# A change to a kernel

A Trainium2 kernel in Tile for eight cores. Each change is traced through the code before it is run; then its result is given, and at the end why.

## The inputs

From the reference program:

~~~python
D_MODEL = 1024
BATCH = 1
SEQ = 1024
DEPTH = 2
GRID_W = 64
CTX_LEN = 256
N_BRANCH = 4
BRANCH_W = 256
EPS = 1e-6
ROPE_BASE = 10000.0
BLOCK = 128
NEG_INF = -1e30
POOL_WINDOWS = (2, 4, 8, 16)
POOL_GROUP = BRANCH_W // len(POOL_WINDOWS)
MLA_HEADS = 4
MLA_NOPE = 64
MLA_ROPE = 32
MLA_V = 64
MLA_Q_RANK = 192
MLA_KV_RANK = 128
DIFF_HEADS = 4
DIFF_QK = 32
DIFF_V = 2 * DIFF_QK
SWA_HEADS = 4
SWA_KV_HEADS = 2
SWA_HEAD = 64
SWA_WINDOW = 128
SPLITS = (
    ('pool_in', BRANCH_W),
    ('mla_cq', MLA_Q_RANK),
    ('mla_ckv', MLA_KV_RANK),
    ('mla_kr', MLA_ROPE),
    ('diff_q', DIFF_HEADS * 2 * DIFF_QK),
    ('diff_k', DIFF_HEADS * 2 * DIFF_QK),
    ('diff_v', DIFF_HEADS * DIFF_V),
    ('swa_q', SWA_HEADS * SWA_HEAD),
    ('swa_k', SWA_KV_HEADS * SWA_HEAD),
    ('swa_v', SWA_KV_HEADS * SWA_HEAD),
    ('gates', N_BRANCH * BRANCH_W),
    ('merge', N_BRANCH * D_MODEL),
)
IN_COLS = sum(w for _, w in SPLITS)
_drawn_inputs = setup_float32
def setup_float32(seed: int = 0) -> dict:
    key = jax.random.key(0)
    ks = jax.random.split(key, 24)
    L = DEPTH
    def nrm(k, shape, s):
        return jax.random.normal(k, shape, jnp.float32) * s
    return {
        'x': nrm(ks[0], (BATCH, SEQ, D_MODEL), 1.0),
        'c': nrm(ks[1], (BATCH, D_MODEL), 1.0),
        'ctx': nrm(ks[2], (BATCH, CTX_LEN, D_MODEL), 1.0),
        'c_ctx': nrm(ks[3], (D_MODEL,), 1.0),
        'w_mod': nrm(ks[4], (L, D_MODEL, 3 * D_MODEL), 0.5 * D_MODEL ** -0.5),
        'b_mod': nrm(ks[5], (L, 3 * D_MODEL), 0.01),
        'g_pre': 1.0 + nrm(ks[6], (L, D_MODEL), 0.05),
        'g_post': 1.0 + nrm(ks[7], (L, D_MODEL), 0.05),
        'w_in': nrm(ks[8], (L, D_MODEL, IN_COLS), D_MODEL ** -0.5),
        'w_pool': nrm(ks[9], (L, len(POOL_WINDOWS), POOL_GROUP, POOL_GROUP), POOL_GROUP ** -0.5),
        's_pool': 1.0 + nrm(ks[10], (L, BRANCH_W), 0.05),
        'g_cq': 1.0 + nrm(ks[11], (L, MLA_Q_RANK), 0.05),
        'w_uq': nrm(ks[12], (L, MLA_Q_RANK, MLA_HEADS * (MLA_NOPE + MLA_ROPE)), MLA_Q_RANK ** -0.5),
        'g_ckv': 1.0 + nrm(ks[13], (L, MLA_KV_RANK), 0.05),
        'w_uk': nrm(ks[14], (L, MLA_KV_RANK, MLA_HEADS * MLA_NOPE), MLA_KV_RANK ** -0.5),
        'w_uv': nrm(ks[15], (L, MLA_KV_RANK, MLA_HEADS * MLA_V), MLA_KV_RANK ** -0.5),
        'lam_q1': nrm(ks[16], (L, DIFF_QK), 0.1),
        'lam_k1': nrm(ks[17], (L, DIFF_QK), 0.1),
        'lam_q2': nrm(ks[18], (L, DIFF_QK), 0.1),
        'lam_k2': nrm(ks[19], (L, DIFF_QK), 0.1),
        'g_diff': 1.0 + nrm(ks[20], (L, DIFF_V), 0.05),
        'sink': nrm(ks[21], (L, SWA_HEADS), 0.5),
        'w_br': nrm(ks[22], (L, N_BRANCH, BRANCH_W, D_MODEL), BRANCH_W ** -0.5),
        'w_out': nrm(ks[23], (L, D_MODEL, D_MODEL), D_MODEL ** -0.5),
    }
def setup_float32(seed=0):
    import zlib
    import numpy as np
    out = dict(_drawn_inputs(seed))
    spreads = {}
    factors = {'b_mod': 3.038,
     'g_post': 2.801,
     's_pool': 3.756,
     'g_cq': 8.0,
     'g_ckv': 8.0,
     'lam_q1': 4.642,
     'lam_q2': 5.247,
     'lam_k2': 5.109,
     'g_diff': 4.497,
     'sink': 64.0}
    for name, (base, spread) in spreads.items():
        noise = np.random.default_rng([zlib.crc32(name.encode()), seed]).standard_normal(out[name].shape)
        drawn = base * np.exp(spread * noise) if base else spread * noise
        out[name] = __import__('jax').numpy.asarray(drawn.astype(out[name].dtype))
    for name, factor in factors.items():
        out[name] = (out[name] * factor).astype(out[name].dtype)
    return out
def setup_inputs():
    return {k: jnp.asarray(v).astype(jnp.bfloat16) for k, v in setup_float32(0).items()}
~~~

## The kernel

This version passes the check below. Parts that the changes do not touch are left out, as marked.

~~~python
import math
import numpy as np
import ml_dtypes
import concourse.bass as bass
from concourse import mybir
A = mybir.ActivationFunctionType
O = mybir.AluOpType
X = mybir.AxisListType.X
BF = mybir.dt.bfloat16
HF = mybir.dt.float16
F32 = mybir.dt.float32
AXES = ("core_a", "core_b", "hbm")
GRP = [list(range(8))]
EPS = 1e-6
NEG = -1e30
def input_shard_spec():
    return {
        "x": (None, AXES, None),
        "ctx": (None, AXES, None),
        "w_mod": (None, None, AXES),
        "b_mod": (None, AXES),
        "w_br": (None, None, None, AXES),
    }
def _rot(dim, total, lo=0):
    m = np.zeros((128, 128), np.float32)
    h = dim // 2
    for base in range(lo, total, dim):
        for i in range(h):
            m[base + i + h, base + i] = -1.0
            m[base + i, base + i + h] = 1.0
    return m
def _rope(tok, dim):
    n = dim // 4
    inv = np.exp(-math.log(10000.0) * np.arange(n, dtype=np.float32) / n).astype(np.float32)
    row = (tok // 64).astype(np.float32)
    col = (tok % 64).astype(np.float32)
    ang = np.concatenate([row[:, None] * inv, col[:, None] * inv], axis=-1)
    return np.cos(ang), np.sin(ang)
def _common():
    bs = np.zeros((128, 128), np.float32)
    for p in range(128):
        for q in range(128):
            bs[p, q] = 1.0 if p % 32 == q % 32 else 0.0
    return np.concatenate([np.eye(128, dtype=np.float32), _rot(32, 128), _rot(64, 128), _rot(32, 96, 64), bs], axis=1)
def _rope_tables():
    out = np.zeros((8, 128, 6, 160), np.float32)
    kr = np.zeros((8, 128, 2, 32), np.float32)
    for c in range(8):
        tok = c * 128 + np.arange(128)
        for ti, (dim, total, lo) in enumerate(((32, 128, 0), (64, 128, 0), (32, 96, 64))):
            cs, sn = _rope(tok, dim)
            cT = np.ones((128, 160), np.float32)
            sT = np.zeros((128, 160), np.float32)
            for p in range(lo, total):
                j = (p - lo) % dim % (dim // 2)
                cT[p, :128] = cs[:, j]
                sT[p, :128] = sn[:, j]
            out[c, :, 2 * ti] = cT
            out[c, :, 2 * ti + 1] = sT
        cs, sn = _rope(tok, 32)
        kr[c, :, 0] = np.concatenate([cs, cs], axis=1)
        kr[c, :, 1] = np.concatenate([-sn, sn], axis=1)
    return out.reshape(8, 128, 960), kr.reshape(8, 128, 64)
def _pool_band(n, w):
    b = np.zeros((n, n), np.float32)
    for t in range(n):
        lo = min(max(t - w // 2, 0), n)
        hi = min(max(t - w // 2 + w, 0), n)
        b[lo:hi, t] = 1.0 / (hi - lo)
        b[t, t] -= 1.0
    return b
POOL_IDX = {(0, 0): 0, (0, 1): 1, (3, 2): 2, (3, 3): 3, (3, 4): 4, (7, 6): 5, (7, 7): 6}
def _pool_mask_tables():
    out = np.zeros((8, 128, 11 * 64 + 128 + 512), np.float32)
    for c in range(8):
        g, par = c // 2, c % 2
        w = (2, 4, 8, 16)[g]
        bl = _pool_band(1024, w)
        bc = _pool_band(256, w)
        tb = np.zeros((128, 11, 64), np.float32)
        for (b, bp), i in POOL_IDX.items():
            o = b * 128 + par * 64
            tb[:, i] = bl[bp * 128:(bp + 1) * 128, o:o + 64]
        for j in range(2):
            cols = np.concatenate([np.arange(16) + r * 32 + par * 16 for r in range(4 * j, 4 * j + 4)])
            for jp in range(2):
                tb[:, 7 + 2 * j + jp] = bc[jp * 128:(jp + 1) * 128][:, cols]
        out[c, :, :704] = tb.reshape(128, 704)
        j = np.arange(128)[:, None]
        t = np.arange(64)[None, :] + par * 64
        left = np.where(j <= t, 0.0, NEG)
        right = np.where(j >= t, 0.0, NEG)
        out[c, :, 704:768] = left
        out[c, :, 768:832] = right
        mq = np.full((128, 4, 128), NEG, np.float32)
        mq[0:64, 0] = right.T
        mq[0:64, 1] = 0.0
        mq[0:64, 2] = left.T
        mq[64:128, 1] = right.T
        mq[64:128, 2] = 0.0
        mq[64:128, 3] = left.T
        out[c, :, 832:] = mq.reshape(128, 512)
    return out
def _bc(ap, axis, n):
    ap = ap.unsqueeze(axis)
    shape = list(ap.shape)
    shape[axis] = n
    return ap.broadcast_to(shape)
def kernel(tc, ins, outs):
    nc = tc.nc
    with (
        nc.allow_low_precision(reason="bf16 operands, fp32 accumulation"),
        tc.sbuf_pool(name="sb", bufs=1) as sb,
        tc.psum_pool(name="ps", bufs=1) as pp,
    ):
        _body(tc, nc, ins, outs[0], sb, pp)
def _body(tc, nc, ins, out, sb, pp):
    PE, V, S, G, Q = nc.tensor, nc.vector, nc.scalar, nc.gpsimd, nc.sync
    pid = nc.partition_id()
    gid = pid // 2
    par = pid % 2
    def T(shape, dt, name, bufs=None, tag=None):
        return sb.tile(shape, dt, name=name, tag=tag or name, bufs=bufs or 1)
    def P1(dt=F32, shape=(128, 512)):
        return pp.tile(list(shape), dt, name="b1", tag="b1", bufs=4)
    def P2():
        return pp.tile([128, 2, 512], F32, name="b2", tag="b2", bufs=2)
    hfa = lambda a: np.ascontiguousarray(a).astype(np.float16)
    bfa = lambda a: np.ascontiguousarray(a).astype(ml_dtypes.bfloat16)
    rope_np, kr_np = _rope_tables()
    d_com = nc.inline_tensor(hfa(_common()[:, 0:512]), name="tcommon")
    d_idb = nc.inline_tensor(bfa(np.eye(128)), name="tidb")
    d_rope = nc.inline_tensor(hfa(rope_np), name="trope")
    d_kr = nc.inline_tensor(np.ascontiguousarray(kr_np), name="tkr")
    pm_np = _pool_mask_tables()
    d_pt = nc.inline_tensor(hfa(pm_np[:, :, 0:704]), name="tpool")
    d_mk = nc.inline_tensor(bfa(pm_np[:, :, 704:1344]), name="tmask")
    d_bs = nc.inline_tensor(np.ascontiguousarray(_common()[:, 512:640]), name="tbs")
    VR = T([48, 128], BF, "VR")
    identB = T([128, 128], BF, "identB")
    Q.dma_start(out=VR[0:8, :], in_=ins["c"][0, :].rearrange("(k p) -> k p", p=128))
    S.dma_start(out=VR[8:16, :], in_=ins["c_ctx"][:].rearrange("(k p) -> k p", p=128))
    Q.dma_start(out=VR[16:22, :], in_=ins["b_mod"][:, :].rearrange("l (k p) -> (l k) p", p=128))
    S.dma_start(out=VR[22:38, :], in_=ins["g_pre"][:, :].rearrange("l (k p) -> (l k) p", p=128))
    Q.dma_start(out=identB[:], in_=d_idb[:, :])
    xb = T([128, 1024], BF, "xb", tag="xn")
    xcb = T([128, 256], BF, "xcb")
    S.dma_start(out=xb[:], in_=ins["x"][0])
    for j in range(4):
        S.dma_start(out=xcb[32 * j:32 * j + 32, :], in_=ins["ctx"][0][:, 256 * j:256 * j + 256])
    def ld(dst, src, dep=None, eng=None):
        if dep is not None:
            idx = (slice(0, 1),) + (0,) * (len(dst.shape) - 2) + (slice(0, 1),)
            (eng or V).tensor_copy(dst[idx], dep)
        Q.dma_start(out=dst, in_=src)
    def rstd(dst, ms):
        G.tensor_scalar(ms, ms, EPS, None, O.add)
        G.tensor_tensor(dst, ms, mhalf[:, 0:dst.shape[1]], O.pow)
    def warm(n, rhs):
        pw = P1()
        for _ in range(n):
            PE.matmul(pw[:] if len(rhs.shape) == 2 else pw[:].rearrange("p (a b) -> p a b", b=rhs.shape[2]), ident, rhs, start=True, stop=True)
    def load_wmod(l, tag, size, dep=None):
        w_ = T([128, size], BF, "wmod%d" % l, tag=tag)[:, 0:3072].rearrange("p (k c) -> p k c", k=8)
        ld(w_, ins["w_mod"][l].rearrange("(k p) c -> p k c", p=128), dep)
        return w_
    wmod0 = load_wmod(0, "hA", 10240)
    com = T([128, 512], HF, "com")
    S.dma_start(out=com[:], in_=d_com[:, :])
    ident = com[:, 0:128]
    pmD, pmS, pmM = com[:, 128:256], com[:, 256:384], com[:, 384:512]
    bsf = T([128, 128], F32, "bsf")
    S.dma_start(out=bsf[:], in_=d_bs[:, :])
    vecT = T([128, 48], F32, "vecT")
    pv = P1(BF, (128, 1024))
    PE.transpose(pv[:, 0:38], VR[0:38, :], identB[0:38, 0:38])
    V.tensor_copy(vecT[:, 0:38], pv[:, 0:38])
    tnh = T([128, 16], F32, "tnh")
    cs = T([128, 2, 8], HF, "cs")
    S.activation(tnh[:], vecT[:, 0:16], A.Tanh, scale=0.5)
    V.scalar_tensor_tensor(cs[:].rearrange("p v k -> p (v k)"), tnh[:], 1.0, vecT[:, 0:16], O.add, O.mult)
    def fence(tile_ap, dep, eng=None):
        (eng or V).tensor_copy(tile_ap, dep)
    mods, scls, gatebs = [None, None], [None, None], [None, None]
    def gather(dst, src, pat):
        with tc.collective(replica_groups=GRP, shared_outs=[dst], sems=1) as cc:
            (r,) = cc.sems
            inc = cc.remote_dma_broadcast_einops(dst, src, remote_sem=r, repeat=pat)
            cc.wait_inc(r, inc, acquire=[dst])
    def a2a(dst, src, pat="R p S f -> S p R f"):
        with tc.collective(replica_groups=GRP, shared_outs=[dst], sems=1) as cc:
            (r,) = cc.sems
            inc = cc.remote_dma_broadcast_einops(dst, src, remote_sem=r, rearrange=pat)
            cc.wait_inc(r, inc, acquire=[dst])
    def modulation(l, wmod):
        pm = P1()
        for b in range(3):
            for k in range(8):
                PE.matmul(pm[:, 2 * b:2 * b + 2], wmod[:, k, 128 * b:128 * b + 128], cs[:, :, k], start=(k == 0), stop=(k == 7))
        modT = T([128, 3, 2], F32, "modT")
        V.scalar_tensor_tensor(modT[:], pm[:, 0:6].rearrange("p (a v) -> p a v", v=2), 0.5, _bc(vecT[:, 16 + 3 * l:19 + 3 * l], 2, 2), O.mult, O.add)
        modA = T([128, 8, 6], F32, "modA%d" % l)
        gather(modA[:], modT[:].rearrange("p a v -> p (a v)"), "R p f -> S p R f")
        md = modA[:].rearrange("p r (b v) -> p (r b) v", v=2)
        scl = T([128, 2, 8], F32, "scl%d" % l)
        gb = T([128, 2, 8], HF, "gateb%d" % l)
# ... lines 207 to 221 left out
    PS = T([128, 8, 256], HF, "PS")
# ... lines 223 to 228 left out
    Q.dma_start(out=rope[:].rearrange("p a b -> p (a b)"), in_=d_rope[bass.ds(pid, 1)].rearrange("a p f -> (a p) f"))
    krt = T([128, 2, 32], F32, "krt")
    Q.dma_start(out=krt[:].rearrange("p a b -> p (a b)"), in_=d_kr[bass.ds(pid, 1)].rearrange("a p f -> (a p) f"))
# ... lines 232 to 247 left out
        S.dma_start(out=VR[42:44, :], in_=ins["g_ckv"][:, :])
        S.dma_start(out=VR[44:46, 64:128], in_=ins["g_diff"][:, :])
        S.dma_start(out=VR[46:48, 64:128], in_=ins["s_pool"][:, bass.ds(gid * 64, 64)])
# ... lines 251 to 274 left out
    XS = {"X1": 4160, "X2": 4160, "X3": 1920}
    def XT(name, tag, dt=HF):
        return T([128, XS[tag]], dt, name, tag=tag)[:]
    def load_wq(l, part, dep=None, mid=None, eng=None):
        W = ins["w_in"][l].rearrange("(k p) c -> p k c", p=128)
# ... lines 280 to 306 left out
    def load_small(l, dep=None):
        W = ins["w_in"][l].rearrange("(k p) c -> p k c", p=128)
        wuq = T([128, 2, 384], BF, "wuq")
        ld(wuq[:, 0], ins["w_uq"][l, 0:128], dep)
        ld(wuq[0:64, 1], ins["w_uq"][l, 128:192], dep)
        wuk = T([128, 256], BF, "wuk")
        wuv = T([128, 256], BF, "wuv")
        ld(wuk[:], ins["w_uk"][l], dep)
        ld(wuv[:], ins["w_uv"][l], dep)
        return wuq, wuk, wuv
    def load_gate(l, dep=None):
        W = ins["w_in"][l].rearrange("(k p) c -> p k c", p=128)
        wg = T([128, 8, 4, 64], BF, "wg")
        for i, r in enumerate((1, 2, 3, 0)):
            ld(wg[:, :, i], W[:, :, bass.ds(gid * 64 + (1888 + 256 * r), 64)], dep)
        wp = T([64, 64], BF, "wp")
        ld(wp[:], ins["w_pool"][l, bass.ds(gid, 1)].rearrange("a c d -> (a c) d"), dep)
        return wg, wp
    def load_merge(l, dep=None):
        W = ins["w_in"][l].rearrange("(k p) c -> p k c", p=128)
        wm = T([128, 8, 4, 128], BF, "wm")
        for r in range(4):
            if dep is not None:
                fence(wm[0:1, 0, r, 0:1], dep)
            Q.dma_start(out=wm[:, :, r], in_=W[:, :, bass.ds(pid * 128 + (2912 + 1024 * r), 128)])
        return wm
    def load_wo(l, dep=None):
        wos = []
        for hf in range(2):
            w_ = T([128, 4096 + 64 * hf], BF, "wo%d" % hf, tag="wo" if hf == 0 else "Y2")[:, 0:4096].rearrange("p (k c) -> p k c", k=8)
            if dep is not None:
                fence(w_[0:1, 0, 0:1], dep)
            Q.dma_start(out=w_, in_=ins["w_out"][l].rearrange("(k p) c -> p k c", p=128)[:, :, 512 * hf:512 * hf + 512])
            wos.append(w_)
        return wos
# ... lines 342 to 355 left out
    for l in range(2):
# ... lines 357 to 362 left out
        def wq(k, a, b):
            for lo, hi, t_, o_ in wqs[l]:
                if lo <= a and b <= hi:
                    return t_[:, k, o_ + a - lo:o_ + b - lo]
            raise ValueError((a, b))
# ... lines 368 to 390 left out
        for k in range(8):
            src = pt2[k % 2][:, 64 * k - 64 * (k % 2):64 * k - 64 * (k % 2) + 128]
            if k % 2:
                S.activation(hT[:, k, 0:128], src, A.Identity, scale=scl[:, 0, k:k + 1], bias=mod[:, k, 0:1])
            else:
                V.tensor_scalar(hT[:, k, 0:128], src, scl[:, 0, k:k + 1], mod[:, k, 0:1], O.mult, O.add)
        ptc = P1(HF, (128, 1024))
        tmpc = T([128, 2, 4, 32], F32, "tmpc")
        for c in range(2):
            PE.transpose(ptc[:, 128 * c:128 * c + 128], xnc[:, 128 * c:128 * c + 128], ident)
        for c in range(2):
            sc_c = scl[:, 1].rearrange("p (j c) -> p j c", c=2)[:, :, c]
            sh_c = mod[:, 0:8, 1].rearrange("p (j c) -> p j c", c=2)[:, :, c]
            V.tensor_tensor(tmpc[:, c], ptc[:, 128 * c:128 * c + 128].rearrange("p (j t) -> p j t", j=4), _bc(sc_c, 2, 32), O.mult)
            dst = hT[:].rearrange("p (j c) t -> p j c t", c=2)
            V.tensor_tensor(dst[:, :, c, 128:160], tmpc[:, c], _bc(sh_c, 2, 32), O.add)
        hC = T([128, 8, 4, 32], HF, "hC")
        V.tensor_copy(hC[:], _bc(hT[:, :, 128:160], 2, 4))
        def gather_h():
            hA = T([128, 10240], HF, "hA")[:].rearrange("p (r f) -> p r f", r=8)
            gather(hA, hT[:].rearrange("p k t -> p (k t)"), "R p f -> S p R f")
            return hA.rearrange("p r (k t) -> p r k t", k=8)
        hAv = gather_h()
# ... lines 414 to 442 left out
        def tmain(cols):
            ps = P1()
            for b, c0 in enumerate(cols):
                for k in range(8):
                    PE.matmul(ps[:, 160 * b:160 * b + 160], wq(k, c0, c0 + 128), hT[:, k, :], start=(k == 0), stop=(k == 7))
            return ps
        def trope(cols, pmat, ti, ps):
            n = len(cols)
            za = T([128, 2, 160], HF, "za", 2)
            zs = T([128, 2, 160], HF, "zs", 2)
            cv = _bc(rope[:, 2 * ti], 1, n)
            sv = _bc(rope[:, 2 * ti + 1], 1, n)
            V.tensor_tensor(za[:, 0:n], ps[:, 0:160 * n].rearrange("p (b t) -> p b t", b=n), cv, O.mult)
            V.tensor_tensor(zs[:, 0:n], ps[:, 0:160 * n].rearrange("p (b t) -> p b t", b=n), sv, O.mult)
            p2 = P2()[:, 0]
            PE.matmul(p2[:, 0:160 * n], ident, za[:, 0:n].rearrange("p b t -> p (b t)"), start=True, stop=False)
            PE.matmul(p2[:, 0:160 * n], pmat, zs[:, 0:n].rearrange("p b t -> p (b t)"), start=False, stop=True)
            return p2[:, 0:160 * n].rearrange("p (b t) -> p b t", b=n)
# ... lines 461 to 510 left out
        for h in range(4):
            dst = pq[0:96, h // 2, 160 * (h % 2):160 * (h % 2) + 160]
            for c in range(2):
                kk = 128 if c == 0 else 64
                PE.matmul(dst, wuq[0:kk, c, 96 * h:96 * h + 96], cqT[0:kk, c, :], start=(c == 0), stop=(c == 1))
        zq = T([128, 2, 320], HF, "zq")
        S.copy(zq[0:96], pq[0:96, :, 0:320])
# ... lines 518 to 573 left out
        NQ = 8 * nq
# ... lines 575 to 591 left out
        NT = 1280 if first else 1024
        mgt = []
        msegs = [(0, 512), (512, 1024)] + ([(1024, 1280)] if first else [])
        def mpieces():
            yield from vpieces()
            yield from gpieces()
            mgt.append(T([128, 5120], HF, "mg")[:, 0:4 * NT].rearrange("p (r n) -> p r n", r=4))
            mg = mgt[0]
# ... lines 600 to 609 left out
        def fill(n=1):
            for _ in range(n):
                next(mgen, None)
# ... lines 613 to 619 left out
        NS = (0, 0, 1, 1)
# ... lines 621 to 624 left out
        def qlat(t, i0, i1):
            lo, hi, c = types[t][1], types[t][2], types[t][6]
            return Qc[lo:hi, c, 64 * i0:64 * i1]
        def qctx(t):
            lo, hi, c = types[t][1], types[t][2], types[t][6]
            return Qc[lo:hi, c, 512:640]
        def klat(t, r0, r1):
            K, lo, hi, o = types[t][:4]
            if r1 == r0 + 1:
                return K[lo:hi, r0, o + 80:o + 208]
            return K[lo:hi, r0:r1, o + 80:o + 208]
        def kctx(t, r0, r1):
            lo, hi, c = types[t][1], types[t][2], types[t][6]
            return Kc[lo:hi, c, 32 * r0:32 * r1]
        def negmax_rows(ts):
            n = NS[types[ts[0]][5]]
            pn = P1()
            for i in range(4):
                PE.matmul(pn[:, 128 * i:128 * i + 128], nmT[:, n, i], ident, start=True, stop=True)
            for j, t in enumerate(ts):
                hi, ci = types[t][2], types[t][6]
                (S.copy if j == 0 else V.tensor_copy)(Qc[hi - 1:hi, ci, 0:512], pn[hi - 1:hi, :])
        def kchunk(t, c):
            return klat(t, 4 * c, 4 * c + 4) if c < 2 else kctx(t, 0, 8)
# ... lines 649 to 703 left out
        def maxctx(ts):
# ... lines 705 to 711 left out
            for t in ts:
                K, lo, hi, o, sc, ti, ci = types[t]
                col = hi - 1
                src = pmc[:, slot[t] // 256:slot[t] // 256 + 1]
                if t == "s":
                    V.tensor_scalar(nmT[:, NS[ti], 4, col:col + 1], src, 1.0 / 64, nsink[:, l:l + 1], O.mult, O.min)
                else:
                    V.tensor_scalar(nmT[:, NS[ti], 4, col:col + 1], src, 1.0 / 64, None, O.mult)
            pn = P1()
            for n in sorted({NS[types[t][5]] for t in ts}):
# ... lines 722 to 728 left out
        def vlat(t, r):
            return vr[0][:, r, voff[t]:voff[t] + 65]
        def vctx(t, j):
            return Vc[:, j, voff[t]:voff[t] + 65]
# ... lines 733 to 779 left out
            def blk(ps, off, b):
                lo, hi = max(0, b - 1), min(7, b + 1)
                c0 = off + 64 * (lo - b + 1)
                c1 = off + 64 * (hi - b + 2)
                PE.matmul(ps[:, c0:c1], klat(t, b, b + 1), qlat(t, lo, hi + 1), start=True, stop=False, skip_group_check=True)
                if b > 0:
                    PE.matmul(ps[:, off:off + 64], identB[:], mL, start=False, stop=(b == 7), skip_group_check=True)
                if b < 7:
                    PE.matmul(ps[:, off + 128:off + 192], identB[:], mR, start=False, stop=True, skip_group_check=True)
# ... lines 789 to 819 left out
        YA = T([128, 5, 128], HF, "YA")
        YB = T([128, 5, 64], HF, "YB")
        rcp = T([128, 4, 5], F32, "rcp")
        yg = T([128, 1280], HF, "yg")[:, 0:2 * NQ].rearrange("p (a n) -> p a n", a=2)
        gva = gvq[:, l:l + 1]
        gvb = gvq[:, 2 + l:3 + l]
        def gate_out(rows, pair, src, gvec):
            s = slice(*rows)
            V.scalar_tensor_tensor(yg[s, pair], src[s, 0:NQ], gvec[s], gt[s, pair], O.mult, O.mult)
        def run(g):
            for _ in g:
                fill(1)
        for n, _ in enumerate(maxgen_d()):
            fill(1)
        if first:
            modulation(1, wmod1)
            maxctx(["d0", "s", "d1"])
        wos = load_wo(l, hAv[0:1, 0, 0, 0:1])
        gm = maxgen("m")
        pd0, pd1 = probs_d(gm)
        for _ in gm:
            fill(1)
        if first:
            maxctx(["m"])
        Vc = T([128, 2, 260], HF, "Vc")
        Vrq = vr[0].rearrange("p (j q) f -> p j q f", q=4)
        for q in range(4):
            V.tensor_copy(Vc[32 * q:32 * q + 32], Vrq[32 * q:32 * q + 32, :, q, 260:520])
        o0 = pvmul("d0", *pd0)
        V.reciprocal(rcp[:, 0, 0:nqt], o0[:, 0:nqt, 64])
        t0 = T([128, 5, 64], F32, "t0")
        V.tensor_tensor(t0[:, 0:nqt], o0[:, 0:nqt, 0:64], _bc(rcp[:, 0, 0:nqt], 2, 64), O.mult)
        def ub(b):
            return vr[0][:, b, 195:259]
        pl_sb = T([64, 640], HF, "plsb")
        pp_ = P2()
        ppf = pp_[:].rearrange("p b f -> p (b f)")
        for b in range(8):
            src = [bp for bp in (b - 1, b, b + 1) if 0 <= bp < 8]
            bb = b if b in (0, 7) else 3
            for n, bp in enumerate(src):
                PE.matmul(ppf[0:64, 64 * b:64 * b + 64], ub(bp), ptab[:, POOL_IDX[(bb, bb + bp - b)]], start=(n == 0), stop=(n == len(src) - 1))
        if first:
            for j in range(2):
                for jp in range(2):
                    PE.matmul(ppf[0:64, 512 + 64 * j:576 + 64 * j], Vc[:, jp, 195:259], ptab[:, 7 + 2 * j + jp], start=(jp == 0), stop=(jp == 1))
        npl = 640 if first else 512
        V.tensor_copy(pl_sb[:, 0:npl], ppf[0:64, 0:npl])
        pw = P2()
        pwf = pw[:].rearrange("p b f -> p (b f)")
        PE.matmul(pwf[64:128, 0:512], wp[:], pl_sb[:, 0:512], start=True, stop=True)
        if first:
            PE.matmul(pwf[64:128, 512:640], wp[:], pl_sb[:, 512:640], start=True, stop=True)
        gate_out((64, 128), 1, pwf, gvb)
        if first:
            wg, wp = load_gate(1)
        o1 = pvmul("d1", *pd1)
        V.reciprocal(rcp[:, 1, 0:nqt], o1[:, 0:nqt, 64])
        V.tensor_scalar(rcp[:, 1, 0:nqt], rcp[:, 1, 0:nqt], nlam[:, l:l + 1], None, O.mult)
        t1 = T([128, 5, 64], F32, "t1")
        V.tensor_tensor(t1[:, 0:nqt], o1[:, 0:nqt, 0:64], _bc(rcp[:, 1, 0:nqt], 2, 64), O.mult)
        V.tensor_tensor(t0[:, 0:nqt], t0[:, 0:nqt], t1[:, 0:nqt], O.add)
        V.tensor_tensor(t1[:, 0:nqt], t0[:, 0:nqt], t0[:, 0:nqt], O.mult)
        dss = T([128, 5], F32, "dss")
        drs = T([128, 5], F32, "drs")
        V.tensor_reduce(dss[:, 0:nqt], t1[:, 0:nqt], X, O.add)
        sc2 = (1 - lam_init[l]) ** -2
        V.tensor_scalar(dss[:, 0:nqt], dss[:, 0:nqt], sc2 / 64, EPS * sc2, O.mult, O.add)
        G.tensor_tensor(drs[:, 0:nqt], dss[:, 0:nqt], mhalf[:, 0:nqt], O.pow)
        V.tensor_tensor(YA[:, 0:nqt, 64:128], t0[:, 0:nqt], _bc(drs[:, 0:nqt], 2, 64), O.mult)
        if first:
            load_wq(1, "P")
            load_wq(1, "V")
        gs = maxgen("s")
        pm_ = probs("m", gs)
        for _ in gs:
            fill(1)
        fill(99)
        yAll = T([128, 10240], HF, "yA", tag="hA")[:].rearrange("p (a f) -> p a f", a=2)
        yAv = [yAll[:, a, 0:8 * NQ].rearrange("p (r n) -> p r n", r=8) for a in range(2)]
        def agy(pair):
            gather(yAv[pair], yg[:, pair], "R p f -> S p R f")
        om = pvmul("m", *pm_)
        V.reciprocal(rcp[:, 3, 0:nqt], om[:, 0:nqt, 64])
        V.tensor_tensor(YA[:, 0:nqt, 0:64], om[:, 0:nqt, 0:64], _bc(rcp[:, 3, 0:nqt], 2, 64), O.mult)
        pta = P1(HF, (128, 1024))
        for i in range(nqt):
            PE.transpose(pta[:, 128 * i:128 * i + 128], YA[:, i], ident)
        gate_out((0, 128), 0, pta, gva)
        agy(0)
        if first:
            load_wq(1, "X3", yAv[0][0:1, 0, 0:1], eng=G)
        probs_win()
        ps_ = probs("s")
        os_ = pvmul("s", *ps_)
        es = T([128, 5], F32, "es")
        S.activation(es[:, 0:nqt], nmT[:, 1, 0:nqt, 64], A.Exp, scale=scS * 64, bias=sink[:, l:l + 1])
        V.tensor_tensor(es[:, 0:nqt], es[:, 0:nqt], os_[:, 0:nqt, 64], O.add)
        V.reciprocal(rcp[:, 2, 0:nqt], es[:, 0:nqt])
        V.tensor_tensor(YB[:, 0:nqt], os_[:, 0:nqt, 0:64], _bc(rcp[:, 2, 0:nqt], 2, 64), O.mult)
        ptb = P1(HF, (128, 1024))
        for i in range(nqt):
            PE.transpose(ptb[0:64, 128 * i:128 * i + 128], YB[:, i], ident)
        gate_out((0, 64), 1, ptb, gvb)
        agy(1)
        if first:
            dep1 = yAv[1][0:1, 0, 0:1]
            load_wq(1, "X1", dep1, eng=G)
        gG = T([128, 1024], F32, "gG")
        for hf in range(2):
            pg = P1()
            for k in range(4):
                PE.matmul(pg[:, 128 * k:128 * k + 128], gateb[:, 0, 4 * hf + k:4 * hf + k + 1].broadcast_to([128, 128]), ident, start=True, stop=True)
            V.tensor_tensor(gG[:, 512 * hf:512 * hf + 512], pg[:], gpost[:, 512 * hf:512 * hf + 512], O.mult)
        if first:
            gGc = T([128, 256], F32, "gGc")
            pgc = P1()
            for c in range(2):
                for j in range(4):
                    PE.matmul(pgc[32 * j:32 * j + 32, 128 * c:128 * c + 128], gateb[:, 1, 2 * j + c:2 * j + c + 1].broadcast_to([128, 32]), ident, start=True, stop=True)
            V.tensor_tensor(gGc[:], pgc[:, 0:256], gpostc[:], O.mult)
        nt = 160 if first else 128
        msd = T([128, 8, 160], HF, "msd", tag="hT")[:, :, 0:nt]
        mg = mgt[0]
        accA = P2()
        acc = []
        steps = [(pair, si) for pair in range(2) for si in range(len(msegs))]
        def br_mm(pair, si):
            pb = [P1(), P1()]
            for pa in ((si,) if si < 2 else (0, 1)):
                for g4 in range(4):
                    for h in range(2):
                        s = slice(64 * h, 64 * h + 64)
                        if si < 2:
                            PE.matmul(pb[h][:, 0:512], wbr[s, pair, g4], yAv[pair][s, 2 * g4 + pa, 0:512], start=(g4 == 0), stop=(g4 == 3))
                        else:
                            PE.matmul(pb[h][:, 0:256].rearrange("p (r a t) -> p r a t", a=2, t=16)[:, :, pa], wbr[s, pair, g4],
                                      yAv[pair][s, 2 * g4 + pa, 512:640].rearrange("p (r t) -> p r t", r=8), start=(g4 == 0), stop=(g4 == 3))
            a0, a1 = msegs[si]
            tms = []
            for h in range(2):
                tm = T([128, 512], HF, "tm", 4)
                V.scalar_tensor_tensor(tm[:, 0:a1 - a0], mg[:, ((1, 2), (3, 0))[pair][h], a0:a1], 1.0, pb[h][:, 0:a1 - a0], O.add, O.mult)
                tms.append(tm)
            return tms
        def br_acc(pair, si, tms):
            n = msegs[si][1] - msegs[si][0]
            if pair == 0:
                acc.append(accA[:, si] if si < 2 else P2()[:, 0])
            for h in range(2):
                PE.matmul(acc[si][:, 0:n], ident, tms[h][:, 0:n], start=(pair == 0 and h == 0), stop=(pair == 1 and h == 1))
            if pair == 1:
                dst = msd[:, :, 64 * si:64 * si + 64] if si < 2 else msd[:, :, 128:160]
                S.copy(dst, acc[si][:, 0:n].rearrange("p (r t) -> p r t", r=8))
        prev = None
        for st_ in steps:
            tms = br_mm(*st_)
            if prev is not None:
                br_acc(*prev)
            prev = (*st_, tms)
        br_acc(*prev)
        mrc = T([128, 1280], HF, "mrc", tag="yg")[:, 0:8 * nt].rearrange("p (r t) -> p r t", r=8)
        a2a(mrc, msd)
        warm(10, msd[:, 0:4, 0:128])
        st2 = T([128, 2], F32, "st2")
        rs2 = T([128, 2], F32, "rs2")
        if first:
            poc = P1()
            for r in range(8):
                for j in range(4):
                    PE.matmul(poc[32 * j:32 * j + 32, 0:256], mrc[:, r, 128:160], wos[j // 2][:, r, 256 * (j % 2):256 * (j % 2) + 256], start=(r == 0), stop=(r == 7))
            S.activation(junk[:, 0:256], poc[:, 0:256], A.Square, scale=1.0 / 32.0, accum_out=st2[:, 1:2])
            upc = T([128, 256], F32, "upc")
            V.tensor_tensor(upc[:], poc[:, 0:256], gGc[:], O.mult)
        po = P2()
        for hf in range(2):
            for r in range(8):
                PE.matmul(po[:, hf], mrc[:, r, 0:128], wos[hf][:, r], start=(r == 0), stop=(r == 7))
            if first and hf == 0:
                pst = P1()
                PE.matmul(pst[:, 0:1], bsf[:], st2[:, 1:2], start=True, stop=True)
                G_in = T([128, 1], F32, "gin")
                V.tensor_scalar(G_in[:], pst[:, 0:1], EPS, None, O.add)
                G.tensor_tensor(rs2[:, 1:2], G_in[:], mhalf[:, 0:1], O.pow)
        up = T([128, 1024], F32, "up")
        st3 = T([128, 3], F32, "st3")
        for hf in range(2):
            S.activation(junk[:, 512 * hf:512 * hf + 512], po[:, hf], A.Square, scale=1.0 / 32.0, accum_out=st3[:, hf:hf + 1])
            hf = 1 - hf
            V.tensor_tensor(up[:, 512 * hf:512 * hf + 512], po[:, hf], gG[:, 512 * hf:512 * hf + 512], O.mult)
        G.tensor_scalar(st3[:, 2:3], st3[:, 0:1], st3[:, 1:2], EPS, O.add, O.add)
        G.tensor_tensor(rs2[:, 0:1], st3[:, 2:3], mhalf[:, 0:1], O.pow)
        if first:
            V.scalar_tensor_tensor(xc32[:], upc[:], rs2[:, 1:2], xc32[:], O.mult, O.add)
            warm(20, mrc[:, 0:4, 0:128])
            wbr, gpost, gpostc = load_branch(1)
            wm = load_merge(1, mrc[0:1, 0, 0:1])
        else:
            fin = T([128, 1024], BF, "fin", tag="xn")
            V.scalar_tensor_tensor(fin[:], up[:], rs2[:, 0:1], x32[:], O.mult, O.add)
            fA = T([128, 10240], BF, "fA", tag="hA")[:, 0:8192].rearrange("p (r f) -> p r f", r=8)
            gather(fA, fin[:], "R p f -> S p R f")
            Q.dma_start(out=out[0].rearrange("(r p) f -> p r f", p=128), in_=fA)
~~~

## The check

Each version is built for the chip and then run in the instruction-level simulator with its race detector on. The run must end, and the outputs must be finite and agree with the reference within bounds. A version can fail by a data race, a semaphore race, a deadlock, NaN or inf, wrong values, a read of memory that it has not written, or a refusal by the build. The simulator fills memory that was never written with NaN and refuses most reads of bytes that still belong to an earlier tile. Tile gives a tile its slot at its first write; tiles of one tag take their slots in the order in which the code first writes them, while other ready work may be reordered; a deadlock over slots is found when the kernel is built.

## Change 1, to the kernel above

~~~diff
--- before.py
+++ after.py
@@ -3,6 +3,8 @@
 import ml_dtypes
 import concourse.bass as bass
 from concourse import mybir
+from concourse.kernels.custom_comms.operand import DstId, remote_transfer
+from concourse.libnrt import PhysicalAddress, get_dma_mask_from_physical, logical_to_physical_core_id
 A = mybir.ActivationFunctionType
 O = mybir.AluOpType
 X = mybir.AxisListType.X
@@ -1018,5 +1020,19 @@
             fin = T([128, 1024], BF, "fin", tag="xn")
             V.scalar_tensor_tensor(fin[:], up[:], rs2[:, 0:1], x32[:], O.mult, O.add)
             fA = T([128, 10240], BF, "fA", tag="hA")[:, 0:8192].rearrange("p (r f) -> p r f", r=8)
-            gather(fA, fin[:], "R p f -> S p R f")
-            Q.dma_start(out=out[0].rearrange("(r p) f -> p r f", p=128), in_=fA)
+            Q.dma_start(out=out[0, 0:128], in_=fin[:])
+            with tc.collective(replica_groups=GRP, shared_outs=[fA], sems=1) as cc:
+                (r,) = cc.sems
+                for arm in tc.SwitchCoreId([mybir.EngineType.Pool], n=128):
+                    me = arm.logical % 8
+                    base = arm.logical - me
+                    def engines(q):
+                        return get_dma_mask_from_physical(logical_to_physical_core_id(base + q, 0), logical_to_physical_core_id(base, 0))
+                    if me:
+                        to = PhysicalAddress.from_phys(logical_to_physical_core_id(base, 0))
+                        cc.remote_dma_fused([remote_transfer(dst_ids=[DstId(rid=to.rid, pnc=to.pnc)], dma_engine_mask=engines(me),
+                                                             remote_sem=r.sem, src=fin[:], dst=fA[:, me])])
+                    else:
+                        cc.wait_entry_barrier(synchronizes=[fA])
+                        cc.wait_inc(r, sum(engines(q).bit_count() for q in range(1, 8)), acquire=[fA])
+            Q.dma_start(out=out[0, 128:1024].rearrange("(r p) f -> p r f", p=128), in_=fA[:, 1:8])
~~~

### Trace

1. The diff, hunk by hunk.
 - Imports: `DstId`, `remote_transfer`, `PhysicalAddress`, `get_dma_mask_from_physical`, `logical_to_physical_core_id`. No memory is touched.
 - The broadcast `gather(fA, fin[:], ...)` goes, and with it its semaphore `r` and its `cc.wait_inc(r, inc, acquire=[dst])`.
 - A new `Q.dma_start(out=out[0, 0:128], in_=fin[:])` on every core, 128 x 1024 bf16.
 - A new collective with one semaphore and `shared_outs=[fA]`. `SwitchCoreId` on Pool picks an arm by core. Arms with `me` non-zero send `fin` to `fA[:, me]` on the group's core 0. The arm with `me` zero waits.
 - The final DMA now writes `out[0, 128:1024]` from `fA[:, 1:8]`, on every core.
 - Tags: `fin` keeps "xn", `fA` keeps "hA". Sizes do not change.

2. Shapes. `fin` is [128, 1024] BF. `fA[:, me]` is [128, 1024] from the view `p (r f) -> p r f` with r=8, so source and destination match, 2048 bytes per partition. `out[0, 0:128]` is [128, 1024]. `out[0, 128:1024]` is 896 rows = 7 x 128, so its view is [128, 7, 1024], equal to `fA[:, 1:8]`. Indices run 1 to 7, so row r*128+p receives slot r at partition p, as before. All are bf16 and the DMAs leave from the sync queue without a cast. This place closes on arithmetic.

3. Does the first output DMA read `fin` after its write? `V.scalar_tensor_tensor(fin[:], up[:], rs2[:, 0:1], x32[:], ...)` writes all of `fin`, and the DMA names the same tile, so Tile orders the read after it. The two output DMAs cover rows 0 to 127 and 128 to 1023, which are disjoint. No overlap exists, so their completion order is irrelevant.

4. Which rows are right, core by core? On core 0, `fin` holds tokens 0 to 127, since the residual shard follows the core number, so `out[0, 0:128]` is right. On core 3 the same line puts tokens 384 to 511 into rows 0 to 127 of core 3's own `out`. On core 7 it puts tokens 896 to 1023 there. Earlier every core wrote the full, identical `out`. Now only core 0 can hold the full result. Whether the check compares the copies of the other cores is not stated by the printed lines; this is kept for the end.

5. The semaphore on core 0. For `me` = 1, 2, ..., 7 a sender uses `dma_engine_mask=engines(me)` and `remote_sem=r.sem`. The receiver waits for `sum(engines(q).bit_count() for q in range(1, 8))`, with the same function over the same q and the same `base`. If each engine of a mask posts one increment, the total equals the wait exactly. The Trainium skill's DMA page says that a DMA's semaphore counts the participating engines, each posting a strongly ordered +1 that lands after its data; the sum over all seven senders is then only met when all have landed. No smaller set of senders reaches the total. Whether the fused call posts precisely one per mask bit rests on a library that is not printed; the counting is consistent as written.

6. Can a sender write `fA` on core 0 before core 0 is finished with the old contents of the slot? The slot "hA" holds `yA` of l=1, read by `br_mm` on TensorE. Core 0 calls `cc.wait_entry_barrier(synchronizes=[fA])`, and the collective names `shared_outs=[fA]`. A sender at this point has also received `mrc` through `a2a(mrc, msd)`, and core 0's `msd` is produced from `acc`, which is produced from the matmuls that read `yAv`. So data reaching any sender's `fin` already depends on core 0's last read of `yAv`: `br_mm(1, 1)` precedes `br_acc`, whose `S.copy` fills `msd`, which core 0 then sends. That data chain closes the write-after-read on core 0.

7. Do senders keep `fin` alive until the send has finished? Nothing is written to tag "xn" after `fin` in l=1, so no overwrite follows. Closed.

8. Who writes `fA[:, 1:8]` before the last DMA reads it? On core 0, slots 1 to 7 are filled by seven remote writes, and `acquire=[fA]` follows the wait. On core 3: the only writes in the collective are directed to `DstId(rid=to.rid, pnc=to.pnc)` with `to` the physical address of `base`, that is core 0. Core 3's arm has the send alone, with no wait and no acquire. No line writes core 3's own `fA`. The broadcast that did so was removed in the same hunk. `fA` is a fresh tile in the slot of tag "hA", previously held by `yAll`.

9. What would core 3 then read? The last DMA stands outside the switch, so every core issues it. It reads elements 1024 to 8191 of the slot, 14336 bytes per partition. The earlier tile `yA` filled these in l=1 with `yAv[0]` at 0 to 8*NQ and `yAv[1]` from 5120 on. These bytes belong to an earlier tile on cores 1 to 7, or are unwritten under the name `fA`. Could `shared_outs=[fA]` make Tile take the tile as written everywhere? That gives `fA` its slot and an order for the later DMA, so no build deadlock follows, but it puts no bytes there. The simulator's rule concerns the bytes: most reads of another tile's bytes are refused. The same is met on core 1, core 3 and core 7 alike.

10. Could a guard skip the DMA on those cores? The `Q.dma_start` for rows 128 onward is at the indentation of the `else` branch of `if first`, not under an arm. No guard exists. It would be harmless only if the simulator treats the tile as claimed by `shared_outs` and the comparison takes core 0 alone.

11. Weighing. Shapes, the semaphore sum and the reuse of the slot on core 0 close. The remaining fault is certain on every schedule: seven cores read a `fA` that nobody fills on them. Met first would be the refused read; behind it stand wrong rows in the outputs of cores 1 to 7. The design appears to care for core 0's output only, which leaves a real chance of passing if the collective's claim on `fA` silences the read check. The forecast is a read of memory still holding another tile's data.

Verdict before the run: it reads memory that it has not written, or goes out of bounds (chance of passing: 36 in 100).

### Result

The version read memory that it had not written, or went out of bounds.

~~~text
concourse.bass_interp.WorkerFailure: Worker process crashed during simulation: 2 (exit code 1), 3 (exit code 1), 4 (exit code 1), 5 (exit code 1), 7 (exit code 1)
Worker 2 raised RuntimeError: Attempt to read data for sbuf tensor fA_2793 (id: 244) accessed memory that's potentially conflicting with
- hA_1767 (line 125, id: 171)
- yA_2537 (line 125, id: 226)
~~~

## Trying a fix

Steps 8 to 10 found this fault: worker 2 reads fA_2793 over bytes still held by yA_2537 and hA_1767, through the unguarded `fA[:, 1:8]` DMA. The repair issues that read on core 0 alone, because filling the other cores by the broadcast would undo the change.

~~~diff
--- before.py
+++ after.py
@@ -1036,3 +1036,5 @@
                         cc.wait_entry_barrier(synchronizes=[fA])
                         cc.wait_inc(r, sum(engines(q).bit_count() for q in range(1, 8)), acquire=[fA])
-            Q.dma_start(out=out[0, 128:1024].rearrange("(r p) f -> p r f", p=128), in_=fA[:, 1:8])
+            for arm in tc.SwitchCoreId([mybir.EngineType.Pool], n=128):
+                if arm.logical % 8 == 0:
+                    G.dma_start(out=out[0, 128:1024].rearrange("(r p) f -> p r f", p=128), in_=fA[:, 1:8])
~~~

Only core 0 now reads `fA[:, 1:8]`, after the join and hence after the largest announced count. The DMA moves to the Pool queue because the switch covers Pool alone; shapes and dtypes stay equal. Risks are an empty arm on seven cores, a sender that is not ordered behind the entry barrier, and a comparison that includes the incomplete outputs of cores 1 to 7. The matching receiver count favours a pass. Chance of passing: 68 in 100.

The patched version passed the check.

The run confirms that confining the read of `fA[:, 1:8]` to core 0 clears the refused read, and that the DMA works from the Pool queue; it does not show the behaviour on a chip, where the patched version was not run. The patch cures the fault. It gives up the sync queue for this DMA and keeps the gather to core 0. On the other seven cores `out` stays incomplete, since the change sends the shards to core 0 alone.

## Why change 1 failed

The rule comes from the check: most reads of bytes that still belong to an earlier tile are refused. Naming `fA` in `shared_outs=` puts no bytes in it. Before the change the broadcast `gather(fA, fin[:], ...)` filled all eight slots on every core, so the unguarded DMA was safe.

A chip would copy stale bytes into rows 128 to 1023 of the `out` of cores 1 to 7.

The trace in hindsight. Steps 8 and 9 decided it: the sends target core 0 alone, and the DMA reads `fA[:, 1:8]` everywhere. Step 9 is slightly false in "The earlier tile `yA` filled these in l=1": likely elements 8*NQ to 5119 still held `hA`, as the message names both tiles. NQ rests on left-out lines.

Two doubts are settled. `shared_outs=[fA]` does not mark the bytes written (steps 9 and 11). Step 4's doubt is settled by the patched version, which was accepted although on cores 1 to 7 it puts each core's own tokens in rows 0 to 127 and leaves the other rows unwritten. So the wrong rows that step 11 places behind the refused read would not by themselves have failed the check. Step 5's count stands in the patched version too. Steps 1, 5 and 8 are loose where they treat `cc.wait_inc` as a wait in the arm: by default the call executes nothing, and later accesses to `fA` wait for the declared count.

To carry over. When a broadcast to all cores becomes a gather to one core, check that every core which still reads the destination has had those bytes written, by a transfer or by its own code. Where a read is confined by a switch, check that the switch covers the engine issuing it.
